# A change to a kernel

A Trainium2 kernel in raw Bass. Each change is traced through the code before it is run; then its result is given, and at the end why.

## The inputs

From the reference program:

~~~python
D_MODEL = 1024
BATCH = 1
SEQ = 256
DEPTH = 1
D_MIX = D_MODEL
D_CONV = D_MIX // 2
D_RET = D_MIX - D_CONV
N_RET_HEADS = 4
RET_HEAD_DIM = D_RET // N_RET_HEADS
CONV_WIDTH = 31
CHUNK = 128
D_FF = ((8 * D_MODEL // 3 + 255) // 256) * 256
D_PLE = 256
ROPE_BASE = 10000.0
EPS = 1e-6
D_IN = 2 * D_CONV + 4 * D_RET
DEPTH_2 = 2
GRID_W = 64
CTX_LEN = 256
N_MIXERS = 2
HEAD_DIM = 64
DA_HEADS = D_MODEL // (2 * HEAD_DIM)
NA_HEADS = D_MODEL // HEAD_DIM
NA_WIN_ROWS = 8
NA_WIN_COLS = 16
D_FF_2 = ((8 * D_MODEL + 3 * 256 - 1) // (3 * 256)) * 256
ROPE_THETA = 10000.0
Q_BLOCK = 128
_drawn_inputs = setup_inputs
def setup_inputs(seed=0):
    out = dict(first_inputs(seed))
    for name, value in second_inputs(seed + 1).items():
        if name != "x":
            out[name + "_2"] = value
    return out
def setup_inputs(seed=0):
    import zlib
    import numpy as np
    out = dict(_drawn_inputs(seed))
    spreads = {}
    factors = {'mix_pre_norm': 4.377,
     'conv_dw_b': 4.599,
     'conv_ln_w': 8.0,
     'conv_ln_b': 8.0,
     'mix_post_norm': 7.416,
     'ffn_pre_norm': 7.502,
     'ffn_post_norm': 8.0,
     'ple_post_norm': 8.0,
     'ada_b_2': 4.408,
     'norm_mix_2': 8.0,
     'norm_ffn_2': 5.067,
     'da_lambda_q1_2': 7.526,
     'da_lambda_k1_2': 8.0,
     'da_subln_2': 8.0,
     'na_rpb_2': 200.0,
     'norm_final_2': 23.274}
    for name, (base, spread) in spreads.items():
        noise = np.random.default_rng([zlib.crc32(name.encode()), seed]).standard_normal(out[name].shape)
        drawn = base * np.exp(spread * noise) if base else spread * noise
        out[name] = __import__('jax').numpy.asarray(drawn.astype(out[name].dtype))
    for name, factor in factors.items():
        out[name] = (out[name] * factor).astype(out[name].dtype)
    return out
~~~

## The kernel

This version passes the check below. Parts that the changes do not touch are left out, as marked.

~~~python
from contextlib import ExitStack
import numpy as np
import concourse.bass as bass
from concourse import mybir
F32 = mybir.dt.float32
F32R = mybir.dt.float32r
BF16 = mybir.dt.bfloat16
ALU = mybir.AluOpType
ACT = mybir.ActivationFunctionType
AX_X = mybir.AxisListType.X
P = 128
D = 1024
KT = D // P
SEQ = 256
NT = 2 * SEQ
FF = 2816
FT = FF // P
EPS = 1e-6
HALF = 4
SLOTS = 4
CONV_W = 31
CONV_T = 4
RET_H = 4
DA_H = 8
NA_H = 16
LAM_INIT = 0.2
NEG = -1.0e37
PHASES = [("in_u", 4), ("in_f", 6), ("in_v", 2), ("out", 4), ("pp", 1), ("gu", 22), ("dn", 12), ("pg", 4)]
for _l in range(2):
    PHASES += [(f"q{_l}", 4), (f"k{_l}", 4), (f"v{_l}", 4), (f"wo{_l}", 4), (f"gu{_l}", 22), (f"dn{_l}", 12)]
class Phase:
    def __init__(self, name, step0, steps, pair0):
        self.name, self.step0, self.steps, self.pair0 = name, step0, steps, pair0
        self.per_pair = 3 if name.startswith("dn") else 1
        self.body = 1 if name == "pp" else 2 * self.per_pair
        self.iters = steps // self.body
        self.pairs = 0 if name == "pp" else steps // self.per_pair
def plan():
    out, step, pair = {}, 0, 0
    for name, steps in PHASES:
        out[name] = ph = Phase(name, step, steps, pair)
        step += steps
        pair += ph.pairs
    return out, step
PH, STEPS = plan()
UNITS = 2 * STEPS
PP0 = 2 * PH["pp"].step0
PP_ROW = 2 * PH["pg"].step0 - 2
PP_BANKS = (0, 1, 0, 7)
RET_BANKS = (0, 1, 0, 1)
Q0, QP0 = 2 * PH["q0"].step0, PH["q0"].pair0
V1 = 2 * PH["v1"].step0
CHUNKS, CHUNK = 4, 6
WOVEN = CHUNK * (CHUNKS - 1)
ATT0 = 3 * DA_H
AHEAD = 4
def chunk_unit(n):
    j, m, half = n // CHUNK, n % CHUNK // 2, n % 2
    return Q0 + 8 * m + 2 * j + half
def set_of(w):
    return 1 if w >= WOVEN and w % 2 else 0
CTX_TILES = (range(0, 3), range(3, 6), range(6, KT))
XL_COUNT = {"m0": 6 * KT, "f0": 8 * KT, "m1": 10 * KT, "f1": 11 * KT}
SPREAD = ["pre1", "post1", "fpre1", "fpost1", "ple1", "m0", "f0", "m1", "f1", "final"]
SUMMED = {"post1": "out", "fpost1": "dn", "ple1": "pg", "f0": "wo0", "m1": "dn0", "f1": "wo1", "final": "dn1"}
NORMS = ["pre1", "c0", "post1", "fpre1", "fpost1", "ple1", "m0", "f0", "m1", "f1", "final"]
PCOLS = [("mix_pre", KT), ("mix_post", KT), ("ffn_pre", KT), ("ffn_post", KT), ("ple_post", KT), ("final", KT),
         ("n_mix", 2 * KT), ("n_ffn", 2 * KT), ("ada_b", 96), ("conv_w", CONV_T * CONV_W), ("conv_b", CONV_T),
         ("ln_w", CONV_T), ("ln_b", CONV_T), ("subln", 1), ("lam", 256)]
PAT = {}
_at = 0
for _n, _w in PCOLS:
    PAT[_n] = (_at, _w)
    _at += _w
NPAR = _at
ADA_UNITS = 6 * D // P
ADA_SLOTS = 4
GU_LOOP = 7
ADA_WOVEN = {"out": (1, 2, 0, 2), "gu": (1, 2, 2, 2 * GU_LOOP), "gx": (3, 4, 2 + 2 * GU_LOOP, 3 * (PH["gu"].iters - GU_LOOP))}
# ... lines 80 to 86 stand in the diff
    ADA_WOVEN[_n] = (_per, _slots, _at, _per * PH[_n].pairs)
    _at += _per * PH[_n].pairs
ADA_EARLY = ADA_WOVEN["gu0"][2]
assert _at == 2 * ADA_UNITS and ADA_EARLY == 5 * KT
def ada_row(a):
    return a + (0 if a < 2 * KT or a >= 5 * KT else KT if a < 4 * KT else -2 * KT)
def section(l, part):
    return KT * ([0, 1, 4, 2, 3, 5][part] if l == 0 else part)
def last_tenant(name, s):
    last = None
    for other, (_, slots, a0, units) in ADA_WOVEN.items():
        if other == name:
            return last
        if s < slots:
            last = max(a for a in range(a0, a0 + units) if (a - a0) % slots == s)
def slot_tenants(name, s):
    n = 0
    for other, (_, slots, _, units) in ADA_WOVEN.items():
        if other == name:
            return n
        n += units // slots if s < slots else 0
def build(nc, wall, wada, cond, xin, pin, par, tab, tab_ret, tab_rope, tab_mask, rpb, out):
    with ExitStack() as ctx:
        sems = {}
        def S(name):
            if name not in sems:
                sems[name] = ctx.enter_context(nc.semaphore(name))
            return sems[name]
        base = nc.sbuf_base
        base = (base + 31) // 32 * 32
        limit = nc.sbuf_usable_end
        arena_bytes = (limit - base) // 32 * 32
        ctx.enter_context(nc.sbuf_tensor("arena", [P, arena_bytes // 4], F32))
        cursor = [base]
        def at(name, shape, offset, dt=F32):
            size = 4 * int(np.prod(shape[1:]))
            assert offset + size <= base + arena_bytes, (name, offset + size - base - arena_bytes)
            return nc.alloc_sbuf_tensor_at(name, shape, dt, offset=offset)
        def sb(name, shape, dt=F32):
            o = cursor[0]
            cursor[0] = (o + 4 * int(np.prod(shape[1:])) + 31) // 32 * 32
            return at(name, shape, o, dt)
        class Region:
            def __init__(self, offset, size):
                self.o, self.end = offset, offset + size
            def take(self, name, shape, dt=F32):
                o = self.o
                self.o = (o + 4 * int(np.prod(shape[1:])) + 31) // 32 * 32
                assert self.o <= self.end, (name, self.o - self.end)
                return at(name, shape, o, dt)
        h = sb("h", [P, KT, NT])
        xs_at = cursor[0]
        xhl = sb("xhl", [P, 2, KT, NT], F32R)
        xh, xl = xhl[:, 0, :, :], xhl[:, 1, :, :]
        y = sb("y", [P, KT, NT])
        y_at = cursor[0] - 4 * KT * NT
        raw = sb("raw", [P, SLOTS, HALF, 256])
        wh = sb("wh", [P, SLOTS, HALF, 256], F32R)
        wl = sb("wl", [P, SLOTS, HALF, 256], F32R)
        rstd_at = cursor[0]
        rstd = sb("rstd", [P, SEQ])
        rcol = sb("rcol", [P, NT // P])
        ones = sb("ones", [P, P])
        ident = sb("ident", [P, P])
        mod = sb("mod", [P, 2, 48, 2])
        gsc = sb("gsc", [P, 2, 2, KT, 2])
        lam4 = sb("lam4", [P, 8])
        eps = sb("eps", [P, 1])
        idle = sb("idle", [P, 1])
        led = sb("led", [P, 2, 2])
        big_at = cursor[0]
        BIG = 4 * FT * NT * 2
        assert big_at + BIG <= base + arena_bytes, big_at + BIG - base - arena_bytes
        prm_at = (big_at + BIG + 31) // 32 * 32
        prm = at("prm", [P, NPAR], prm_at)
        sq = at("sq", [P, KT, NT], xs_at)
        fh = {SEQ: at("fh1", [P, FT, SEQ], big_at, F32R), NT: at("fh2", [P, FT, NT], big_at, F32R)}
        fl = {SEQ: at("fl1", [P, FT, SEQ], big_at + 4 * FT * SEQ, F32R),
              NT: at("fl2", [P, FT, NT], big_at + 4 * FT * NT, F32R)}
        xu = {SEQ: at("xu1", [P, 2, KT, 1, SEQ + 2], big_at + 8 * FT * SEQ, F32R),
              NT: at("xu2", [P, 2, KT, 2, SEQ + 2], big_at + BIG - 8 * KT * (NT + 4), F32R)}
        spread = {SEQ: at("spread1", [P, SEQ], big_at + 8 * FT * SEQ + 8 * KT * (SEQ + 2)),
                  NT: at("spread2", [P, NT], big_at + BIG - 8 * KT * (NT + 4) - 4 * NT)}
        sf = at("sf", [P, 2, 2, NT], y_at)
        sil = at("sil", [P, 2, NT], y_at)
        ft = at("ft", [P, 2, NT], y_at + 8 * NT)
        r = Region(big_at, BIG)
        u = r.take("u", [P, 16, SEQ])
        vb = r.take("vb", [P, 2, 512])
        up = r.take("up", [P, CONV_T, CONV_W - 1 + SEQ])
        cy = r.take("cy", [P, CONV_T, SEQ])
        sw = r.take("sw", [P, 8, SEQ])
        st = r.take("st", [P, RET_H, 384])
        on = r.take("on", [P, 2, RET_H, P])
        dt_ = r.take("dt_", [P, RET_H, 384])
        rcs = r.take("rcs", [P, 2, SEQ])
        ssq = r.take("ssq", [P, 8])
        csb = at("csb", [P, 2, D], big_at + BIG - 8 * D)
        ada = at("ada", [P, ADA_SLOTS, D], big_at + BIG - 8 * D - 4 * D * ADA_SLOTS)
        ada_late = at("ada_late", [P, 2, D], y_at + 8 * D)
        spare = (prm_at + 4 * PAT["lam"][0] + 31) // 32 * 32
        unread = nc.alloc_sbuf_tensor_at("unread", [P, D], BF16, offset=spare)
        assert r.o <= big_at + BIG - 8 * D - 4 * D * ADA_SLOTS and spare + 2 * D <= base + arena_bytes
        mix = at("mix", [P, KT, SEQ], y_at)
        r = Region(big_at + 8 * FT * SEQ, BIG - 8 * FT * SEQ - 4 * D * (ADA_SLOTS + 2))
        ptf = r.take("ptf", [P, 2, SEQ])
        pth = r.take("pth", [P, 2, SEQ], F32R)
        ptl = r.take("ptl", [P, 2, SEQ], F32R)
        ppo = r.take("ppo", [P, KT, SEQ])
        r = Region(big_at, BIG)
        qkp = r.take("qk", [P, KT, 2, NT])
        qk = qkp[:].rearrange("p k m t -> p m k t")
        vv = r.take("vv", [P, 4, D])
        rope = r.take("rope", [P, 2, SEQ])
        qkl_at = r.o
        qkr = r.take("qkr", [P, 2, 2, NT])
        qkl = at("qkl", [P, 2, 2, NT], qkl_at, F32R)
        qkh = r.take("qkh", [P, 2, 2, NT], F32R)
        e2 = r.take("e2", [P, 2, 2, 512])
        pt = r.take("pt", [P, 2, 4, P])
        sm = r.take("sm", [P, 6, 16])
        osq = r.take("osq", [P, 2, P])
        ort = r.take("ort", [P, 4, DA_H])
        assert r.o <= big_at + BIG - 8 * D
        swh = at("sww", [P, KT, 2, SEQ], y_at)
        sww = swh[:].rearrange("p k m t -> p m k t")
        r = Region(big_at, BIG)
        q1 = r.take("q1", [P, KT, SEQ])
        k1 = r.take("k1", [P, KT, NT])
        v1 = r.take("v1", [P, 4, D])
        bias = r.take("bias", [P, 2, NA_H, SEQ])
        pt1 = r.take("pt1", [P, 2, 4, P])
        sm1 = at("sm1", [P, 4, 8], rstd_at)
        qks = r.take("qks", [P, 2, SEQ + NT], F32R)
        qksl = r.take("qksl", [P, 2, SEQ + NT], F32R)
        o1 = at("o1", [P, 2, D], y_at)
        e1 = at("e1", [P, 2, 2, 512], y_at + 8 * D)
        mask = at("mask", [P, SEQ], y_at + 12 * D)
        ps = ctx.enter_context(nc.psum_tensor("ps", [P, 8, 512], F32))
        landed = [S(f"landed{k}") for k in range(SLOTS)]
        hi_ready, lo_ready = S("hi_ready"), S("lo_ready")
        units_done = S("units_done")
        ada_landed = [S(f"ada_landed{k}") for k in range(ADA_SLOTS)]
        ada_used = S("ada_used")
        bank_free = S("bank_free")
        def sums(name):
            return rstd_ps if name == "c0" else sums_ps
        def pair_banks(j, n, wide=False):
            if n == SEQ and wide:
                return ps[:, 2 * j:2 * j + 2, 0:SEQ]
            if n == SEQ:
                return ps[:, j, :].rearrange("p (a b) -> p a b", a=2)
            return ps[:, 2 * j:2 * j + 2, :]
        def tile_bank(j, o, n, wide=False):
            return ps[:, j, o * SEQ:o * SEQ + SEQ] if n == SEQ and not wide else ps[:, 2 * j + o, 0:n]
        rope_ps = ps[:, 4, :].rearrange("p (a b) -> p a b", a=2)
        turned_ps = ps[:, 5, :].rearrange("p (a b) -> p a b", a=2)
        ret_ps = ps[:, 6:8, :]
        c0_acc = y[:, 4, SEQ:NT]
        sq_turned = at("sq_turned", [P, SEQ, KT], y_at)
        pre_acc = (y[:, 5, SEQ:NT], y[:, 6, SEQ:NT])
        def raw_tile(k):
            return ps[:, (2, 3, 5, 6)[k % HALF], 0:SEQ]
        def post_tile(k):
            return ps[:, 5 + k % 4 // 2, k % 2 * SEQ:k % 2 * SEQ + SEQ]
        def late_tile(k):
# ... lines 253 to 255 left out
        def led_before(l):
            return (KT + 1) * sum(f"gu{m}" in LED for m in range(l))
# ... lines 258 to 260 left out
        def ada_slot(name, s):
            return ada_late[:, s, :] if name in ("gu0", "dn0") else ada[:, s, :]
# ... lines 263 to 316 left out
        def _(sp):
# ... lines 318 to 334 left out
            def load_ada(name, i, s, moved=0):
# ... lines 336 to 340 left out
                if name == "gu0" and s == 0:
# ... lines 342 to 347 left out
            def stream(u0, u1, name=None):
# ... lines 349 to 357 left out
                def body(i, moved):
                    for s in range(n):
                        if name == "gu0" and isinstance(i, int):
# ... lines 361 to 364 left out
                        if name == "gu0" and isinstance(i, int):
                            turn = (((), (), (0, 1), (2, 3)), ((), (0, 1), (), (2, 3)))[i][s]
                        elif name == "gu0":
# ... lines 368 to 385 left out
                else:
                    if name == "gu0":
# ... lines 388 to 407 left out
            sp.dma_start(csb[:], bass.AP(cond.tensor, 0, [[0, P], [D, 2], [1, D]])).then_inc(S("cond_in"), 16)
# ... lines 409 to 426 left out
            for name in ("gu", "dn", "gu0", "dn0"):
                if name == "gu0":
# ... lines 429 to 558 left out
        def _(act):
# ... lines 560 to 587 left out
            def root(name, n, t0=0):
                act.wait_ge(S("sum_ready"), NORMS.index(name) + 1)
                nc.scalar.activation(rcol[:, t0 // P:n // P], sums(name)[:, t0 // P:n // P], ACT.Sqrt, scale=1.0 / D,
# ... lines 591 to 798 left out
            def gate_up(ph, n, f0):
                def first_led():
# ... lines 801 to 815 left out
                    if ph.name == "gu0":
                        condition_to(csb_late)
                def body(i, ahead=0, first=0):
                    for j in range(first, 2):
# ... lines 820 to 824 left out
                        if split:
# ... lines 826 to 828 left out
                            act.wait_ge(S(f"joined_{ph.name}"), i * 2 + (j + 1 - (ph.name in LED)))
# ... lines 830 to 836 left out
                if ph.name in LED:
                    first_led()
                    body(0, 2, 1)
                else:
                    if ph.name == "gu1":
                        second_step(ph)
                    if ph.name != "gu0":
# ... lines 844 to 872 left out
            for l in range(2):
# ... lines 874 to 985 left out
                led_ahead = f"gu{l}" in LED
# ... lines 987 to 989 left out
                if led_ahead:
                    u_ = 2 * (PH["gu1"].step0 + 2)
# ... lines 992 to 997 left out
                if l == 0 and not led_ahead:
                    for half in range(2):
# ... lines 1000 to 1002 left out
                        u_ = 2 * (PH["gu0"].step0 + 1) + half
# ... lines 1004 to 1007 left out
        def _(pe):
# ... lines 1009 to 1037 left out
            def features(ph, n, a=xh, b=xl, ktiles=KT, fresh=None, wide=False, within=None, first=0):
                led = ph.name in LED
# ... lines 1040 to 1331 left out
            for l in range(2):
# ... lines 1333 to 1503 left out
                if f"gu{l}" in LED:
# ... lines 1505 to 1513 left out
        def _(dve):
# ... lines 1515 to 1589 left out
            def condition(name, i, j, rows=None):
# ... lines 1591 to 1593 left out
                late = name in ("gu0", "dn0")
# ... lines 1595 to 1721 left out
            def gate_up(ph, n, f0):
                def first_led():
                    dve.wait_ge(S("f_lo"), f0 + 1)
                    dve.wait_ge(S("spread_kept"), 2 if n == SEQ and "gu0" in LED else 1)
                    for c in range(n // SEQ):
                        dve.wait_ge(S("led_bias"), (2 if n == SEQ and "gu0" in LED else 0) + c + 1)
# ... lines 1728 to 1741 left out
                def body(i, j0=0):
                    for j in range(j0, 2):
# ... lines 1744 to 1748 left out
                        if ph.name in JOINED:
                            dve.wait_ge(S(f"small_{ph.name}"), i * 2 + (j + 1 - (ph.name in LED)))
# ... lines 1751 to 1760 left out
                if ph.name in LED:
# ... lines 1762 to 1913 left out
            for l in range(2):
# ... lines 1915 to 2062 left out
                take_gated(PH[f"wo{l}"], n, l, 0, f"f{l}", f"gu{l}" in LED)
                recip(f"f{l}", n)
                modulate(l, 1, n, late_tile if l and "gu1" in LED else None)
# ... lines 2066 to 2079 left out
def gate_up_tiles(g, u):
    both = np.stack([g.reshape(D, FT, P), u.reshape(D, FT, P)], axis=2)
    return tiles_of(both.reshape(D, 2 * FF))
def down_tiles(w):
    padded = np.zeros((3 * 1024, D), w.dtype)
# ... lines 2085 to 2114 left out
def axial_order():
    one = np.concatenate([np.arange(0, 16), np.arange(32, 48), np.arange(16, 32), np.arange(48, 64)])
    return (np.arange(0, D, 64)[:, None] + one[None, :]).ravel()
def kernel(**inputs):
# ... lines 2119 to 2127 left out
    for l in range(2):
        qkv = g["da_wqkv_2" if l == 0 else "na_wqkv_2"][0]
        q, k, v = qkv[:, :D], qkv[:, D:2 * D], qkv[:, 2 * D:]
# ... lines 2131 to 2136 left out
    wada = g["ada_w_2"].transpose(0, 2, 1).reshape(2 * ADA_UNITS, P, D)
# ... lines 2138 to 2162 left out
    return np.ascontiguousarray(got.transpose(2, 1, 0).reshape(1, SEQ, D))
~~~

## The check

Each version is built for the chip and then run in the instruction-level simulator with its race detector on. The run must end, and the outputs must be finite and agree with the reference within bounds. A version can fail by a data race, a semaphore race, a deadlock, NaN or inf, wrong values, a read of memory that it has not written, or a refusal by the build. The simulator fills memory that was never written with NaN and refuses most reads of bytes that still belong to an earlier tile.

## Change 1, to the kernel above

~~~diff
--- before.py
+++ after.py
@@ -80,7 +80,7 @@
 OUT = (1, 3, 0, 2, 4, 5, 6, 7)
 GX_ROWS = ((0, 1), (2,))
 JOINED = ('gu1',)
-LED = ("gu1",)
+LED = ('gu0', 'gu1')
 IN_U = (0, 1, 4, 5, 2, 3, 6, 7)
 _at = sum(ADA_WOVEN["gx"][2:])
 for _n, _per, _slots in (("dn", 3, 3), ("gu0", 2, 2), ("dn0", 3, 2)):
~~~

### Trace

1. The diff has one hunk, one line: `LED = ("gu1",)` becomes `LED = ('gu0', 'gu1')`. No tile, shape, bank or tag is declared differently. It switches every test of `ph.name in LED`, `f"gu{l}" in LED`, and `"gu0" in LED`: on ACT in `gate_up` and the layer loop, on PE in `features` and the layer loop, on DVE in `gate_up` and `take_gated`, plus the count in `led_before`. Among the semaphores named in those places are `spread_kept`, `led_bias`, `f_lo` and the weight-slot semaphores.

2. Do the plan's numbers move? `plan()` reads only `PHASES`. First steps: in_u 0, in_f 4, in_v 10, out 12, pp 16, gu 17, dn 39, pg 51, q0 55, k0 59, v0 63, wo0 67, gu0 71, dn0 93, q1 105, k1 109, v1 113, wo1 117, gu1 121. The `ADA_WOVEN` loop does not read `LED`, so its assert on 96 units is unchanged.

3. DVE `first_led`. For layer 0, n = NT = 512, so `range(n // SEQ)` gives c = 0, 1 and the waits on `led_bias` are 1 and 2, with `spread_kept` at 1. For layer 1, n = 256: `2 if n == SEQ and "gu0" in LED else 1` now gives 2, and `led_bias` is 2 + 0 + 1 = 3. Are those counts consistent? Two increments from layer 0 and one from layer 1 make 3, so the thresholds continue cleanly. The producers are in omitted lines.

4. `led_before(l)`: `(KT + 1) * sum(...)`. For l = 1 it moves from 0 to 9; for l = 0 it stays 0. That is the offset expected of one earlier led phase with KT + 1 events. No disagreement is visible.

5. `JOINED` stays `('gu1',)`. Does gu0 being led without being joined leave a wait unmet? DVE waits `small_{ph.name}` only under `if ph.name in JOINED`. The ACT wait on `joined_...` lies under `if split:`, and the definition of `split` is in omitted lines; the printed text does not settle it. For gu1 the expression `j + 1 - (ph.name in LED)` is unchanged.

6. ACT `gate_up` for gu0. Formerly it took the `else`, where `if ph.name != "gu0"` skips something gu0 had done ahead of time. Now it runs `first_led()` and `body(0, 2, 1)`. `first_led` contains `if ph.name == "gu0": condition_to(csb_late)`, so this path has a gu0 form. Steps 0 and 1 of gu0 are then converted on this path or by the layer loop before it.

7. ACT layer loop. At l = 0 the flag `led_ahead = f"gu{l}" in LED` was False and is now True. Two consequences show in the printed lines. First, `if l == 0 and not led_ahead:` no longer runs, so the early work with `u_ = 2 * (PH["gu0"].step0 + 1) + half`, units 144 and 145, is no longer done in that block. Second, `if led_ahead:` runs at l = 0 with `u_ = 2 * (PH["gu1"].step0 + 2)`.

8. Which unit is that? It is 2 * (121 + 2) = 246, whatever l is. At l = 0 the led phase is gu0, whose corresponding unit is 2 * (71 + 2) = 146. In the old version this block ran only at l = 1, where the literal `"gu1"` is the right phase. The constant therefore agrees with passing code and disagrees with the new trip by 100 units.

9. What can unit 246 mean to ACT in layer 0? Weights pass through `SLOTS = 4` slots of `raw`, `wh`, `wl`, guarded by `landed[k]`, `hi_ready`, `lo_ready` and `units_done`. Unit 246 belongs to slot 246 % 4 = 2. At this point the stream stands near unit 142, and four slots hold about four units. Loading 246 needs the units before it consumed, including all of gu0, dn0, q1, k1, v1 and wo1. Those need ACT's halves, and ACT would stand here.

10. Is the use of `u_` a wait? The lines after it, 992 to 997, are omitted. If they wait for the slot's landing or a consumed count derived from 246, ACT blocks, PE cannot get converted gu0 weights, `units_done` stops, and SP cannot reload. The cycle closes. If they only convert with the slot index, slot 2 equals 146 % 4 = 2, so the buffer would coincide by chance. A `landed` threshold would still be about 25 rounds too high. Deadlock is the more direct reading.

11. Remaining place: DVE `modulate(l, 1, n, late_tile if l and "gu1" in LED else None)` keeps None for l = 0, while `take_gated` now gets True. Whether the led PE path for gu0 needs late tiles is in omitted lines; values could also be affected there, but later than ACT's block.

12. Ranking: the hard-coded gu1 unit reached during layer 0 comes first, and points to ACT waiting on a weight unit that depends on ACT itself. Wrong values or a race in the led NT path come behind. The forecast is a hang, with the omitted use of `u_` the remaining uncertainty.

Verdict before the run: it deadlocks (chance of passing: 12 in 100).

### Result

The version read memory that it had not written, or went out of bounds.

~~~text
RuntimeError: Attempt to read data for sbuf tensor csb_88 (id: 46) accessed memory that's potentially conflicting with
  - xu2_72 (line 124, 
~~~

## Trying a fix

No trace step found this overlap. The message, cut after `line 124,`, reports a read of `csb` bytes that `xu2` also claims. `csb` is the last 8 * D = 8192 bytes of BIG = 90112, so it starts at 81920. `xu2` holds 8 * KT * (NT + 4) = 33024 bytes and runs from 57088 to 90112, over all of it. Putting gu0 in `LED` brings `xu2` into use at NT, likely from `take_gated`, before `condition_to(csb_late)` likely reads `csb`. The condition must survive until then. Ending `xu2` at 81920 supplies that without moving the copy to an unprinted, possibly busy target. `spread2` goes to 43008, the last tile of `fh2`, so neither meets `fl2` tile 0. Separately, step 8's fixed gu1 unit, 246 instead of 146, is changed too.

~~~diff
--- before.py
+++ after.py
@@ -165,7 +165,7 @@
               NT: at("fl2", [P, FT, NT], big_at + 4 * FT * NT, F32R)}
         xu = {SEQ: at("xu1", [P, 2, KT, 1, SEQ + 2], big_at + 8 * FT * SEQ, F32R),
-              NT: at("xu2", [P, 2, KT, 2, SEQ + 2], big_at + BIG - 8 * KT * (NT + 4), F32R)}
+              NT: at("xu2", [P, 2, KT, 2, SEQ + 2], big_at + BIG - 8 * D - 8 * KT * (NT + 4), F32R)}
         spread = {SEQ: at("spread1", [P, SEQ], big_at + 8 * FT * SEQ + 8 * KT * (SEQ + 2)),
-                  NT: at("spread2", [P, NT], big_at + BIG - 8 * KT * (NT + 4) - 4 * NT)}
+                  NT: at("spread2", [P, NT], big_at + 4 * FT * NT - 4 * NT)}
         sf = at("sf", [P, 2, 2, NT], y_at)
         sil = at("sil", [P, 2, NT], y_at)
@@ -989,5 +989,5 @@
                 stream_summed(PH[f"wo{l}"], f"f{l}", n, h, (lambda p: unscaled_high(l, n, p)) if led_ahead else None)
                 if led_ahead:
-                    u_ = 2 * (PH["gu1"].step0 + 2)
+                    u_ = 2 * (PH[f"gu{l}"].step0 + 2)
                     between = {7: keep_spread}
                     if l:
~~~

`xu2` now spans 48896 to 81920 and `spread2` 43008 to 45056, so `csb` stays whole. Both lie over `vv` and other attention tiles, which should be dead once wo0 has results, and over feature tiles written after the led step. ACT now names gu0's own unit 146. The risk is a second fault in the unprinted led path at NT: a bank shared with `csb_late`, a count, or an earlier overwrite of `xu2`. That keeps the chance near even. Chance of passing: 42 in 100.

The patched version passed the check.

The run confirms that the patch as a whole, which moves `xu2` off the conflicting bytes, lets the version pass with gu0 still led; it was not run on a chip. The patch cures the overlap, adds no wait and gives up no part of the change. Which lines write `xu2` and read `csb` was guessed from left-out lines. So was the need for the `u_` hunk.

## Why change 1 failed

The deciding rule is the code's own address arithmetic: buffers laid by hand at overlapping bytes may serve only in turns. Before the change the 256-token led phase selected `xu1`, bytes 45056 to 61568 of the region, clear of the condition vector. With gu0 led, the 512-token phase selects `xu2`, whose bytes cover all of `csb`. A chip would be harmed if a read of `csb` that still needs the condition follows a write of `xu2`: the same SBUF bytes would hold `xu2` data in place of the condition vector. No chip run is shown.

The trace in hindsight. Step 1 said that no tile was declared differently, and no later step visited `xu`, `spread` or `csb`. Unchanged declarations were taken for unchanged memory use, although the change leads an NT phase and the dictionary holds a separate `NT: at("xu2", ...)`. Comparing that entry's end with the start of `csb` would have shown the overlap. The line `condition_to(csb_late)` and the gu0 entry of `ADA_WOVEN` pointed to conditioning inside that phase.

The hang that steps 9, 10 and 12 forecast did not show: the run ended on a memory read. The unit arithmetic of step 8 was right, but its use as a wait was supposed. The patched version changed `u_` together with the offsets, so its pass is no evidence that unit 246 blocked ACT. Step 11's worry about `late_tile` did not come true: that line is unchanged in the patched version, which passes.

To carry over. When a flag extends a path to a phase of another size, compute the byte range of each buffer that the new size selects in a hand-laid arena, and compare it with every buffer still live in that phase.
